# A change to a kernel

A Trainium2 kernel in Tile. Each change is traced through the code before it is run; then its result is given, and at the end why.

## The inputs

From the reference program:

~~~python
D_MODEL = 1024
BATCH = 1
SEQ = 2048
DEPTH = 1
CHUNK = 64
D_SSM = D_MODEL // 2
SSM_GROUP = 16
N_SSM_GROUPS = D_SSM // SSM_GROUP
SSM_STATE = 64
D_RWKV = D_MODEL // 2
RWKV_HEAD = 64
N_RWKV_HEADS = D_RWKV // RWKV_HEAD
DECAY_LORA = 64
AAA_LORA = 64
GATE_LORA = 128
D_RWKV_IN = 3 * D_RWKV + GATE_LORA + DECAY_LORA + AAA_LORA
D_IN = D_SSM + D_RWKV_IN + 2 * D_MODEL
D_FF = 4 * D_MODEL
RMS_EPS = 1e-6
GN_EPS = 64e-5
L2_EPS = 1e-12
MIN_NEG_REAL = -1e-4
kernel_name = "hybrid_s5_rwkv7_gated_block"
_first_inputs = setup_inputs
_narrow_inputs = setup_inputs
~~~

The reference program's inputs, by name, type and shape:

~~~text
x: float32 [1, 2048, 1024]
norm1_g: float32 [1, 1024]
w_in: float32 [1, 1024, 4352]
lam_re: float32 [1, 32, 64]
lam_im: float32 [1, 32, 64]
log_dt: float32 [1, 32]
b_re: float32 [1, 32, 64, 16]
b_im: float32 [1, 32, 64, 16]
c_re: float32 [1, 32, 16, 64]
c_im: float32 [1, 32, 16, 64]
d_skip: float32 [1, 512]
w_glu: float32 [1, 512, 512]
b_glu: float32 [1, 512]
mu_rwkv: float32 [1, 1792]
w0: float32 [1, 512]
w2: float32 [1, 64, 512]
a0: float32 [1, 512]
a2: float32 [1, 64, 512]
g2: float32 [1, 128, 512]
k_k: float32 [1, 512]
k_a: float32 [1, 512]
r_k: float32 [1, 8, 64]
lnx_g: float32 [1, 512]
lnx_b: float32 [1, 512]
w_branch: float32 [1, 1024, 1024]
w_out: float32 [1, 1024, 1024]
norm2_g: float32 [1, 1024]
w_ff1: float32 [1, 1024, 4096]
w_ff2: float32 [1, 4096, 1024]
norm_f_g: float32 [1024]
~~~

## The kernel

This version passes the check below. Parts that the changes do not touch are left out, as marked.

~~~python
import math
from contextlib import ExitStack
import numpy as np
import concourse.bass as bass
import concourse.tile as tile
from concourse import mybir
from concourse._compat import with_exitstack
F32 = mybir.dt.float32
F32R = mybir.dt.float32r
U32 = mybir.dt.uint32
I32 = mybir.dt.int32
ACTF = mybir.ActivationFunctionType
ALU = mybir.AluOpType
PSUM = bass.MemoryType.PSUM
DRAM = bass.MemoryType.DRAM
S = 2048
DM = 1024
NK = DM // 128
WT = 512
NW = S // WT
KAPPA = math.exp(-0.5)
VEC = ["norm1_g", "mu_rwkv", "norm2_g", "b_glu", "w0", "a0", "k_k", "k_a", "r_k", "lnx_g", "lnx_b"]
VEC_N = {"norm1_g": 8, "mu_rwkv": 14, "norm2_g": 8}
VOFF = {}
# ... lines 25 to 28 left out
NVEC = _o
CST = [("ident", 128), ("r7", 16), ("bo", 128), ("bo64", 128), ("cent", 128), ("msi", 128),
       ("lvl", 320), ("i64", 64), ("rst", 512)]
COFF = {}
# ... lines 33 to 36 left out
NCST = _o
NCST_A = 144
def shape_constants():
    c = np.zeros((128, NCST), np.float32)
    def put(n, a):
        o, w = COFF[n]
        c[:, o:o + w] = a
# ... lines 44 to 58 left out
    put("rst", np.tile((np.arange(128) % 64 != 0).astype(np.float32), 4)[None, :])
    return np.concatenate([c, lv[0].astype(np.float32)], 1)
NCST_T = NCST + 64
def weave(main, *others, ratio=1):
    others = [g for g in others if g is not None]
    for _ in main:
        for _ in range(ratio):
            for g in list(others):
                if next(g, StopIteration) is StopIteration:
                    others.remove(g)
    for g in others:
        for _ in g:
            pass
def robin(*gens):
    gens = [g for g in gens if g is not None]
    live = [g for g in gens if not getattr(g, "side", False)]
    while live:
        for g in list(gens):
            if next(g, StopIteration) is StopIteration:
                gens.remove(g)
                if g in live:
                    live.remove(g)
class Side:
    side = True
    def __init__(self, g):
        self.g = g
    def __next__(self):
        return next(self.g)
    def __iter__(self):
        return self
class Late:
    def __init__(self, n=1):
        self.q, self.n = [], n
    def put(self, f):
        self.q.append(f)
        while len(self.q) > self.n:
            self.q.pop(0)()
    def flush(self):
        while self.q:
            self.q.pop(0)()
def mm3(nc, ps, wh, wl, xh, xl, start, stop):
    nc.tensor.matmul(ps, wh, xl, start=start, stop=False)
    nc.tensor.matmul(ps, wl, xh, start=False, stop=False)
    nc.tensor.matmul(ps, wh, xh, start=False, stop=stop)
class Net:
    pass
def split_const(x, n):
    parts = []
    for i in range(n):
        if i < n - 1:
            m, e = math.frexp(x)
            p = math.ldexp(round(m * 512), e - 9)
        else:
            p = x
        parts.append(p)
        x -= p
    return parts
def rms_scale(nc, pool, K, xt, name, sq):
    ss = pool.tile([128, 1], F32, tag="ss", name=f"ss{name}")
    nc.scalar.activation(sq, xt, ACTF.Square, accum_out=ss)
    rs = pool.tile([128, 1], F32, tag="rs", name=f"rs{name}")
    nc.gpsimd.tensor_scalar(rs, ss, 1.0 / DM, 1e-6, op0=ALU.mult, op1=ALU.add)
    rq = pool.tile([128, 1], F32, tag="rq", name=f"rq{name}")
    nc.gpsimd.tensor_tensor(rq, rs, K.mhalf, op=ALU.pow)
    return rq
def s5_stream(tc, nc, K, io, u_d, z_d, pool, ps):
    NP = 2
    st = pool.tile([128, 32], F32, name="lam")
    nc.sync.dma_start(st, io["lam"])
    ldt = pool.tile([128, 16], F32, name="ldt")
    for e in range(2):
        nc.sync.dma_start(ldt[64 * e:64 * e + 64, :], io["ldt"][e:e + 1, :].partition_broadcast(64))
    bc = pool.tile([128, 4, 16, 16], F32, name="bc")
    nc.sync.dma_start(bc, io["bc"])
    dsk = pool.tile([128, 512], F32, name="dsk")
    nc.sync.dma_start(dsk, io["dsk"].partition_broadcast(128))
    yield
    def t16(n):
        return pool.tile([128, 16], F32, name=n)
    V = nc.vector
# ... lines 139 to 141 left out
    MAGIC = 12582912.0
    en, er, ep, ex = t16("en"), t16("er"), t16("ep"), t16("ex")
    ei = [pool.tile([128, 16], I32, name=f"ei{i}") for i in range(2)]
# ... lines 145 to 148 left out
        V.tensor_scalar(en, en, MAGIC, None, op0=ALU.add)
        V.tensor_scalar(en, en, MAGIC, None, op0=ALU.subtract)
# ... lines 151 to 156 left out
        V.tensor_scalar(ep, ep, 1.0, None, op0=ALU.add)
        V.tensor_scalar(ex, en, -126.0, 127.0, op0=ALU.max, op1=ALU.min)
        V.tensor_tensor(en, en, ex, op=ALU.subtract)
# ... lines 160 to 167 left out
    V.tensor_tensor(al, lr, dt, op=ALU.mult)
    V.tensor_tensor(th, li, dt, op=ALU.mult)
    exp16(mag, al)
    kq, r0 = t16("kq"), t16("r0")
    V.tensor_scalar(kq, th, 1.0 / (2.0 * math.pi), None, op0=ALU.mult)
    V.tensor_scalar(kq, kq, MAGIC, None, op0=ALU.add)
    V.tensor_scalar(kq, kq, MAGIC, None, op0=ALU.subtract)
# ... lines 175 to 185 left out
    PW = pool.tile([128, 2, 9, 16], F32, name="PW")
    PR = pool.tile([128, 2, 9, 16], F32, name="PR")
    A8 = pool.tile([128, 2, 16, 16], F32, name="A8")
    NI = pool.tile([128, 2, 16, 16], F32, name="NI")
# ... lines 190 to 194 left out
    def cmul(orr, oi, ar, ai, br, bi):
        V.tensor_tensor(c1, ai, bi, op=ALU.mult)
        V.tensor_tensor(c2, ai, br, op=ALU.mult)
        V.tensor_tensor(orr, ar, br, op=ALU.mult)
        V.tensor_tensor(oi, ar, bi, op=ALU.mult)
        V.tensor_tensor(orr, orr, c1, op=ALU.subtract)
        V.tensor_tensor(oi, oi, c2, op=ALU.add)
# ... lines 202 to 213 left out
    V.tensor_tensor(den, lr, lr, op=ALU.mult)
    V.tensor_tensor(c1, li, li, op=ALU.mult)
    V.tensor_tensor(den, den, c1, op=ALU.add)
    V.reciprocal(den, den)
    V.tensor_scalar(xm1, PW[:, 0, 1, :], 1.0, None, op0=ALU.subtract)
    V.tensor_tensor(c1, xm1, lr, op=ALU.mult)
    V.tensor_tensor(c2, PW[:, 1, 1, :], li, op=ALU.mult)
    V.tensor_tensor(c1, c1, c2, op=ALU.add)
    V.tensor_tensor(qr, c1, den, op=ALU.mult)
    V.tensor_tensor(c1, PW[:, 1, 1, :], lr, op=ALU.mult)
    V.tensor_tensor(c2, xm1, li, op=ALU.mult)
    V.tensor_tensor(c1, c1, c2, op=ALU.subtract)
    V.tensor_tensor(qi, c1, den, op=ALU.mult)
    bb = pool.tile([128, 2, 16, 16], F32, name="bb")
    t256 = pool.tile([128, 16, 16], F32, tag="tg", name="t256")
# ... lines 229 to 236 left out
    CB = pool.tile([128, 2, NP, 2, 16], F32, name="CB")
    FB = pool.tile([128, 2, NP, 2, 8, 16], F32, name="FB")
    X = pool.tile([128, 2, NP, 257], F32, name="X")
    TZ = pool.tile([128, 8, 2 * NP, 16], F32, name="TZ")
# ... lines 241 to 245 left out
    def s5ps(n):
        return ps.tile([128, 512], F32, tag="s5", name=n)
    def prev_x(c0):
        return X[:, :, :, c0:c0 + 128]
    for q in range(16 // NP):
# ... lines 251 to 253 left out
        ut = pool.tile([128, 2, 8, fw], F32, tag="ut", name=f"ut{q}")
        for hf in range(2):
            nc.sync.dma_start(ut[:, hf], u_d.rearrange("(h c t) f -> h c t f", h=2, t=8)[hf, :, :, f0:f0 + fw])
        G = pool.tile([128, 2, NP, 8, 16], F32, tag="G", name=f"G{q}")
        tg = pool.tile([128, NP, 8, 16], F32, tag="tg", name=f"tg{q}")
        shp = [128, NP, 8, 16]
        def pw(a, i, lo):
            return a[:, i, lo:lo + 8, p0:p0 + NP].rearrange("p t g -> p g t").unsqueeze(3).to_broadcast(shp)
        def mb(a, i):
            return a[:, i, p0:p0 + NP, :].unsqueeze(2).to_broadcast(shp)
        V.tensor_tensor(G[:, 0], pw(PR, 0, 1), mb(bb, 0), op=ALU.mult)
        V.tensor_tensor(tg, pw(PR, 1, 1), mb(bb, 1), op=ALU.mult)
        V.tensor_tensor(G[:, 0], G[:, 0], tg, op=ALU.subtract)
        V.tensor_tensor(G[:, 1], pw(PR, 0, 1), mb(bb, 1), op=ALU.mult)
        V.tensor_tensor(tg, pw(PR, 1, 1), mb(bb, 0), op=ALU.mult)
# ... lines 269 to 273 left out
        F0 = pool.tile([128, 2, NP, 8, 16], F32, tag="F0", name=f"F0{q}")
        V.tensor_tensor(F0[:, 0], pw(PW, 0, 1), mb(bc, 2), op=ALU.mult)
        V.tensor_tensor(tg, pw(PW, 1, 1), mb(bc, 3), op=ALU.mult)
        V.tensor_tensor(F0[:, 0], F0[:, 0], tg, op=ALU.subtract)
        V.tensor_tensor(F0[:, 1], pw(PW, 1, 1), mb(bc, 2), op=ALU.mult)
        V.tensor_tensor(tg, pw(PW, 0, 1), mb(bc, 3), op=ALU.mult)
# ... lines 280 to 292 left out
        E = pool.tile([128, 2, NP, 128], F32, tag="E", name=f"E{q}")
# ... lines 294 to 299 left out
        KK = pool.tile([128, 2 * NP, 16], F32, tag="KK", name=f"KK{q}")
# ... lines 301 to 306 left out
        ug = pool.tile([128, 2, 2 * NP, 8, 16], F32, tag="ug", name=f"ug{q}")
# ... lines 308 to 310 left out
        uT = pool.tile([128, 2 * NP, 256], F32, tag="uT", name=f"uT{q}")
        for half in range(NP):
# ... lines 313 to 328 left out
        XB = X[:, :, :, 1:257].rearrange("p r g (b i) -> p r g b i", i=16)
        m1 = pool.tile([128, 2, NP, 16], F32, tag="m1", name=f"m1{q}")
        m2 = pool.tile([128, 2, NP, 16], F32, tag="m2", name=f"m2{q}")
        def cof(a, ri, k, n):
            return a[:, ri, k, p0:p0 + NP].unsqueeze(2).to_broadcast([128, NP, n])
        def caxpy(dst, src, k, n, d1, d2):
            for ri in range(2):
                V.tensor_tensor(d1[:, ri, :, 0:n], src[ri], cof(A8, 0, k, n), op=ALU.mult)
                V.tensor_tensor(d2[:, ri, :, 0:n], src[1 - ri], cof(NI, ri, k, n), op=ALU.mult)
            V.tensor_tensor(d1[:, :, :, 0:n], d1[:, :, :, 0:n], d2[:, :, :, 0:n], op=ALU.add)
            V.tensor_tensor(dst, dst, d1[:, :, :, 0:n], op=ALU.add)
# ... lines 340 to 347 left out
        f1 = pool.tile([128, 15, 15], F32, tag="f1", name=f"f1{q}")
        f2 = pool.tile([128, 15, 15], F32, tag="f2", name=f"f2{q}")
        for g in range(NP):
            for ri in range(2):
                def pwb(a, r):
                    return a[:, r, 0:15, p0 + g].unsqueeze(1).to_broadcast([128, 15, 15])
                def car(r):
                    return XB[:, r, g, 0:15, 15:16].to_broadcast([128, 15, 15])
# ... lines 356 to 361 left out
        zt = pool.tile([128, 2, 8, fw], F32, tag="ut", name=f"zt{q}")
# ... lines 363 to 378 left out
def phase_a(tc, nc, K, io, u_d, pm_d, h_d, z_d):
    with ExitStack() as st:
        hpool = st.enter_context(tc.tile_pool(name="a_h", bufs=1))
        psm = st.enter_context(tc.tile_pool(name="a_psm", bufs=4, space=PSUM))
        pss = st.enter_context(tc.tile_pool(name="a_pss", bufs=4, space=PSUM))
        HH = [hpool.tile([128, NK, S // 2], F32R, name=f"hh{i}") for i in range(2)]
        HL = [hpool.tile([128, NK, S // 2], F32R, name=f"hl{i}") for i in range(2)]
        g1 = K.vec("norm1_g")
        with ExitStack() as s2:
            np_ = s2.enter_context(tc.tile_pool(name="a_n", bufs=2))
            wuh = np_.tile([128, 4, NK, 128], F32R, name="wuh", bufs=1)
            wul = np_.tile([128, 4, NK, 128], F32R, name="wul", bufs=1)
            def norm_window(w):
                xn = []
                for i in range(4):
                    t = 4 * w + i
                    xt = np_.tile([128, DM], F32, tag="xt", name=f"xt{t}")
                    nc.sync.dma_start(xt, io["x"][128 * t:128 * t + 128, :])
                    xs = np_.tile([128, DM], F32, tag="xn", name=f"xn{t}", bufs=5)
# ... lines 398 to 402 left out
                for k in range(NK):
                    pt = pss.tile([128, 512], F32, tag="s5", name=f"pt{w}_{k}")
# ... lines 405 to 414 left out
            def do_spill():
                while spill:
                    w = spill.pop(0)
                    o = 512 * (w % 2)
                    nc.sync.dma_start(h_d[0, w], HH[w // 2][:, :, o:o + 512].bitcast(F32))
                    nc.sync.dma_start(h_d[1, w], HL[w // 2][:, :, o:o + 512].bitcast(F32))
            def u_half(h):
                late = Late()
                for t in range(8):
                    pu = psm.tile([128, 512], F32, tag="mm", name=f"u{h}_{t}")
# ... lines 425 to 433 left out
                    us = np_.tile([128, 512], F32, tag="us", name=f"us{h}_{t}")
# ... lines 435 to 439 left out
            def wu_load():
                for m in range(4):
                    wr = np_.tile([128, NK, 128], F32, tag="wur", name=f"wur{m}")
                    nc.sync.dma_start(wr, io["win"][m])
                    nc.vector.tensor_copy(wuh[:, m], wr)
                    nc.gpsimd.tensor_tensor(wul[:, m], wr, wuh[:, m], op=ALU.subtract)
                    yield
            weave(norm_window(0))
            weave(norm_window(1), wu_load())
            def rest():
                yield from norm_window(2)
                yield from norm_window(3)
# ... lines 452 to 454 left out
        wp = st.enter_context(tc.tile_pool(name="a_w", bufs=2))
        sp = st.enter_context(tc.tile_pool(name="a_s5", bufs=1))
        mu = K.vec("mu_rwkv")
        om = wp.tile([128, 14], F32, name="om", bufs=1)
        nc.vector.tensor_scalar(om, mu, -1.0, 1.0, op0=ALU.mult, op1=ALU.add)
        def load(m):
            wr = wp.tile([128, NK, 128], F32, tag="wr", name=f"wr{m}")
            nc.sync.dma_start(wr, io["win"][m])
            wh = wp.tile([128, NK, 128], F32R, tag="wh", name=f"wh{m}")
            wl = wp.tile([128, NK, 128], F32R, tag="wl", name=f"wl{m}")
            nc.scalar.copy(wh, wr)
            nc.gpsimd.tensor_tensor(wl, wr, wh, op=ALU.subtract)
            return wh, wl
        def dense():
            nxt = load(4)
            late = Late()
            for m in range(4, 18):
# ... lines 472 to 476 left out
                for w in range(NW):
                    pp = psm.tile([128, 512], F32, tag="mm", name=f"p{m}_{w}")
# ... lines 479 to 484 left out
                    sg = wp.tile([128, 512], F32, tag="sg", name=f"sg{m}_{w}", bufs=3)
# ... lines 486 to 491 left out
                    if w < NW - 1:
                        last = wp.tile([128, 1], F32, tag="lc", name=f"lc{m}_{w}")
# ... lines 494 to 499 left out
def phase_b(tc, nc, K, io, pm_d, ob_d, h_d, gt_d):
    V, A, P, T = nc.vector, nc.scalar, nc.gpsimd, nc.tensor
    NS = S // 128
    with ExitStack() as st:
        cp = st.enter_context(tc.tile_pool(name="b_c", bufs=1))
        ep = st.enter_context(tc.tile_pool(name="b_e", bufs=1))
        xp = st.enter_context(tc.tile_pool(name="b_x", bufs=3))
        ip = st.enter_context(tc.tile_pool(name="b_i", bufs=1))
        gw = st.enter_context(tc.tile_pool(name="b_w", bufs=1))
        psd = st.enter_context(tc.tile_pool(name="b_pd", bufs=2, space=PSUM))
        psg = st.enter_context(tc.tile_pool(name="b_pg", bufs=2, space=PSUM))
        psi = st.enter_context(tc.tile_pool(name="b_pi", bufs=2, space=PSUM))
        psc = st.enter_context(tc.tile_pool(name="b_pc", bufs=1, space=PSUM))
        psy = st.enter_context(tc.tile_pool(name="b_py", bufs=1, space=PSUM))
        ct = cp.tile([128, NCST_T], F32, name="cstb")
        nc.sync.dma_start(ct, io["cst"])
        def cst(n):
            o, w = COFF[n]
            return ct[:, o:o + w]
# ... lines 519 to 525 left out
        lora = cp.tile([128, 512], F32, name="lora")
        nc.sync.dma_start(lora, io["lora"])
        g2 = cp.tile([128, 512], F32, name="g2")
# ... lines 529 to 531 left out
        ika = cp.tile([128, 4], F32, name="ika")
        V.tensor_scalar(ika, k_a, -1.0, 1.0, op0=ALU.mult, op1=ALU.add)
        geps = cp.tile([128, 1], F32, name="geps")
        P.memset(geps, 64e-5)
        cmid = cp.tile([128, 4, 2 * NS + 1], F32, name="cmid")
        eend = cp.tile([128, 4, 2 * NS + 1], F32, name="eend")
        gam = cp.tile([128, 4, 2 * NS + 1], F32, name="gam")
        P.memset(eend, 0.0)
        SB = [cp.tile([128, 4, 128], F32, name=f"SB{i}") for i in range(2)]
        for t in SB:
            P.memset(t, 0.0)
        def gps(n):
            return psg.tile([128, 512], F32, tag="g", name=n)
        D = [dict() for _ in range(NS)]
        def load(s):
            d = D[s]
            for i, n in enumerate(("rm", "km", "vm")):
                d[n] = xp.tile([128, 4, 128], F32, tag=n, name=f"{n}{s}", bufs=3 if n == "vm" else 2)
                nc.sync.dma_start(d[n], pm_d[512 * i:512 * i + 512, 128 * s:128 * s + 128].rearrange(
                    "(h p) t -> p h t", p=128))
            d["xl"] = ep.tile([128, 2, 128], F32, tag="xl", name=f"xl{s}", bufs=2)
            nc.sync.dma_start(d["xl"], pm_d[1536:1792, 128 * s:128 * s + 128].rearrange("(h p) t -> p h t", p=128))
        def fl(a):
            return a.rearrange("p h t -> p (h t)")
        def elem(s):
# ... lines 557 to 562 left out
            def tmp(n):
                return ep.tile([128, 4, 128], F32, tag=n, name=f"{n}{s}")
            A.activation(xl[0:64, 1, :], xl[0:64, 1, :], ACTF.Tanh)
            sg = xp.tile([128, 128], F32, tag="sgx", name=f"sgx{s}", bufs=3)
# ... lines 567 to 575 left out
            sig, aa = tmp("sig"), xp.tile([128, 4, 128], F32, tag="aa", name=f"aa{s}", bufs=2)
# ... lines 577 to 605 left out
            for h in range(4):
                kf = ep.tile([128, 128], F32, tag=f"kf{h}", name=f"kf{s}_{h}")
# ... lines 608 to 612 left out
            AR = xp.tile([128, 4, 2, 128], F32, tag="AR", name=f"AR{s}")
# ... lines 614 to 635 left out
            kt = xp.tile([128, 4, 128], F32, tag="kt", name=f"kt{s}", bufs=2)
            V.tensor_tensor(fl(kt), fl(km), fl(e3), op=ALU.mult)
            d["kt"] = kt
            bv = xp.tile([128, 4, 128], F32, tag="bv", name=f"bv{s}", bufs=3)
# ... lines 640 to 642 left out
        def inv(s):
            d = D[s]
            AR, bt, kt, vm = d["AR"], d["bt"], d["kt"], d["vm"]
            VU = ip.tile([128, 2, 512], F32, tag="VU", name=f"VU{s}", bufs=2)
            KB = ip.tile([128, 2, 512], F32, tag="KB", name=f"KB{s}", bufs=2)
            TM = [ip.tile([128, 4, 2, 2, 64], F32, tag=f"TM{c}", name=f"TM{c}_{s}", bufs=2) for c in range(2)]
# ... lines 649 to 662 left out
            Y = ip.tile([128, 8, 64], F32, tag="Y", name=f"Y{s}", bufs=2)
            X = ip.tile([128, 8, 64], F32, tag="X", name=f"X{s}", bufs=1)
# ... lines 665 to 697 left out
            MV = ip.tile([128, 512], F32, tag="MV", name=f"MV{s}", bufs=2)
# ... lines 699 to 702 left out
        def levels(s, bs):
            d = D[s]
            TM, X, Y = d["TM"], d["X"], d["Y"]
            for b in bs:
                pp = psi.tile([128, 512], F32, tag="i", name=f"P{s}_{b}")
                for c in range(2):
                    tc_ = slice(64 * c, 64 * c + 64)
                    for h in range(8):
                        T.matmul(pp[tc_, 64 * h:64 * h + 64], TM[c][tc_, h // 2, h % 2, 0, :], X[tc_, h, :],
                                 start=True, stop=True)
                Ps = ip.tile([128, 8, 64], F32, tag="Ps", name=f"Ps{s}_{b}", bufs=2)
                A.copy(Ps.rearrange("p h t -> p (h t)"), pp)
                yield
                dp = psi.tile([128, 512], F32, tag="i", name=f"D{s}_{b}")
                for c in range(2):
                    tc_ = slice(64 * c, 64 * c + 64)
                    for h in range(8):
                        T.matmul(dp[tc_, 64 * h:64 * h + 64], Ps[tc_, h, :], Y[tc_, h, :], start=True, stop=True)
                V.copy_predicated(Y, lvl[b].unsqueeze(1).to_broadcast([128, 8, 64]),
                                  dp.rearrange("p (h t) -> p h t", h=8))
# ... lines 723 to 725 left out
        def chain(s):
            d = D[s]
            AR, VU, KB, TM, Y, MV = d["AR"], d["VU"], d["KB"], d["TM"], d["Y"], d["MV"]
            yp = psy.tile([128, 512], F32, tag="y", name=f"y{s}")
            for c in range(2):
                n = 2 * s + c
                tc_ = slice(64 * c, 64 * c + 64)
                S0, S1 = SB[n % 2], SB[(n + 1) % 2]
                rp = psc.tile([128, 512], F32, tag="c", name=f"R{n}")
                for h in range(4):
                    T.matmul(rp[tc_, 128 * h:128 * h + 128], AR[:, h, 0, tc_], S0[:, h, :], start=True, stop=True)
                R = ip.tile([128, 512], F32, tag="R", name=f"Rs{n}", bufs=2)
                V.tensor_tensor(R[tc_, :], rp[tc_, :], MV[tc_, :], op=ALU.add)
                yield
                up = psc.tile([128, 512], F32, tag="c", name=f"U{n}")
                for h in range(8):
                    T.matmul(up[tc_, 64 * h:64 * h + 64], Y[tc_, h, :], R[tc_, 64 * h:64 * h + 64],
                             start=True, stop=True)
                A.copy(VU[tc_, c, :], up[tc_, :])
                yield
                if n < 2 * NS - 1:
                    sp = psc.tile([128, 512], F32, tag="c", name=f"S{n}")
                    for h in range(4):
                        for e in range(2):
                            o = 128 * h + 64 * e
                            T.matmul(sp[64 * e:64 * e + 64, 64 * h:64 * h + 64], KB[:, c, o:o + 64],
                                     VU[:, c, o:o + 64], start=True, stop=True)
                for h in range(4):
                    for e in range(2):
                        er = slice(64 * e, 64 * e + 64)
                        o = 128 * h + 64 * e
                        yo = yp[er, 128 * h + 64 * c:128 * h + 64 * c + 64]
                        T.matmul(yo, S0[:, h, er], AR[:, h, 1, tc_], start=True, stop=False)
                        T.matmul(yo, VU[:, c, o:o + 64], TM[c][:, h, e, 1, :], start=False, stop=True)
                if n < 2 * NS - 1:
                    for e in range(2):
                        er = slice(64 * e, 64 * e + 64)
                        V.tensor_tensor(S1[er, :, er], S0[er, :, er],
                                        sp[er, 0:256].rearrange("p (h t) -> p h t", h=4), op=ALU.add)
# ... lines 765 to 767 left out
            ys = ip.tile([128, 512], F32, tag="ys", name=f"ys{s}", bufs=2)
            A.copy(ys, yp)
            y2 = ip.tile([128, 512], F32, tag="y2", name=f"y2{s}")
            A.activation(y2, yp, ACTF.Square)
            yield
            vp = gps(f"var{s}")
            T.matmul(vp, bo64, y2, start=True, stop=True)
            A.activation(y2, vp, ACTF.Sqrt, bias=geps)
            yield
            V.reciprocal(y2[:, 0:256], y2[:, 0:256])
# ... lines 778 to 782 left out
            for h in range(4):
                T.matmul(gp[:, 128 * h:128 * h + 128], g2[:, 128 * h:128 * h + 128], d["sgx"], start=True, stop=True)
            bv = d["bv"]
            for h in range(4):
                hs = slice(128 * h, 128 * h + 128)
                V.tensor_scalar(ys[:, hs], ys[:, hs], lg[:, h:h + 1], lb[:, h:h + 1], op0=ALU.mult, op1=ALU.add)
            P.tensor_tensor(ys, ys, fl(bv), op=ALU.add)
            yield
# ... lines 791 to 794 left out
        def gates():
            late = Late()
            def loadw(m):
                wr = gw.tile([128, NK, 128], F32, tag="wr", name=f"gwr{m}")
                nc.sync.dma_start(wr, io["win"][18 + m % 16])
                wh = gw.tile([128, NK, 128], F32R, tag="wh", name=f"gwh{m}", bufs=2)
                wl = gw.tile([128, NK, 128], F32R, tag="wl", name=f"gwl{m}", bufs=2)
                A.copy(wh, wr)
                P.tensor_tensor(wl, wr, wh, op=ALU.subtract)
                return wh, wl
            nxt = None
            for w in range(NW):
                hs = []
                for k in range(NK):
                    r = []
                    for i in range(2):
                        t = gw.tile([128, 512], F32R, tag=f"h{i}{k}", name=f"gh{w}_{i}{k}")
                        nc.sync.dma_start(t.bitcast(F32), h_d[i, w, :, k, :])
                        r.append(t)
                    hs.append(r)
                if nxt is None:
                    nxt = loadw(0)
                for _ in range(5):
                    yield
                for m in range(16):
                    wh, wl = nxt
                    j = 16 * w + m
                    if j + 1 < 16 * NW:
                        nxt = loadw(j + 1)
                    pp = psd.tile([128, 512], F32, tag="d", name=f"gp{j}")
                    for k in range(NK):
                        mm3(nc, pp, wh[:, k], wl[:, k], hs[k][0], hs[k][1], k == 0, k == NK - 1)
                        if k % 2 and k < NK - 1:
                            yield
                    sg = gw.tile([128, 512], F32, tag="sg", name=f"gs{j}", bufs=2)
                    A.copy(sg, pp)
                    late.put(lambda m=m, w=w, sg=sg: nc.sync.dma_start(
                        gt_d[128 * m:128 * m + 128, 512 * w:512 * w + 512], sg))
                    yield
            late.flush()
        gg = Side(gates())
        for i in range(NS + 2):
            robin(elem(i) if i < NS else None, gg,
                  chain(i - 2) if i >= 2 else None,
                  inv(i - 1) if 0 <= i - 1 < NS else None)
        for _ in gg:
            pass
def phase_c(tc, nc, K, io, z_d, oa_d, ob_d, gt_d, x1_d):
    V, A, P, T = nc.vector, nc.scalar, nc.gpsimd, nc.tensor
    with ExitStack() as st:
        psm = st.enter_context(tc.tile_pool(name="c_m", bufs=8, space=PSUM))
        wp = st.enter_context(tc.tile_pool(name="c_w", bufs=1))
        wbh = wp.tile([128, 8, NK, 128], F32R, name="wbh")
        wbl = wp.tile([128, 8, NK, 128], F32R, name="wbl")
        def bank(n):
            return psm.tile([128, 512], F32, tag="m", name=n)
        def load_wbr():
            for f in range(8):
                wr = wp.tile([128, NK, 128], F32, tag="wr", name=f"wbr{f}", bufs=2)
                nc.sync.dma_start(wr, io["wbr"][f])
                A.copy(wbh[:, f], wr)
                P.tensor_tensor(wbl[:, f], wr, wbh[:, f], op=ALU.subtract)
                yield
        op = st.enter_context(tc.tile_pool(name="c_o", bufs=1))
        def loado(w):
            r = []
            ts = slice(512 * w, 512 * w + 512)
            for i, src in enumerate((oa_d, ob_d)):
                t = op.tile([128, 4, 512], F32, tag="or", name=f"or{w}_{i}", bufs=2)
                nc.sync.dma_start(t, src[:, ts].rearrange("(k p) t -> p k t", p=128))
                r.append(t)
            return r
        def splito(w, r):
            oh = op.tile([128, 8, 512], F32R, tag="oh", name=f"oh{w}")
            ol = op.tile([128, 8, 512], F32R, tag="ol", name=f"ol{w}")
            cur[:] = [oh, ol]
            for k in range(8):
                A.copy(oh[:, k], r[k // 4][:, k % 4])
                V.tensor_tensor(ol[:, k], r[k // 4][:, k % 4], oh[:, k], op=ALU.subtract)
                yield
        cur = []
        with ExitStack() as s2:
            gp = s2.enter_context(tc.tile_pool(name="c_g", bufs=2))
            wgh = gp.tile([128, 4, 512], F32R, name="wgh", bufs=1)
            wgl = gp.tile([128, 4, 512], F32R, name="wgl", bufs=1)
            bg = K.vec("b_glu")
            def loadz(w):
                zs = []
                for i in range(4):
                    zt = gp.tile([128, 512], F32, tag="zt", name=f"zt{w}_{i}", bufs=8)
                    nc.sync.dma_start(zt, z_d[512 * w + 128 * i:512 * w + 128 * i + 128, :])
                    zs.append(zt)
                return zs
            def tr(w, zs):
                z32 = gp.tile([128, 4, 512], F32, tag="z32", name=f"z32{w}")
                zh = gp.tile([128, 4, 512], F32R, tag="zh", name=f"zh{w}")
                zl = gp.tile([128, 4, 512], F32R, tag="zl", name=f"zl{w}")
                for k in range(4):
                    pt = bank(f"zt{w}_{k}")
                    for i in range(4):
                        T.transpose(pt[:, 128 * i:128 * i + 128], zs[i][:, 128 * k:128 * k + 128], K.ident)
                    A.copy(zh[:, k], pt)
                    V.tensor_copy(z32[:, k], pt)
                    P.tensor_tensor(zl[:, k], z32[:, k], zh[:, k], op=ALU.subtract)
                return z32, zh, zl
            late = Late()
            def glu():
                zs = loadz(0)
                wr = [wp.tile([128, NK, 128], F32, tag="wr", name=f"wgr{k}", bufs=2) for k in range(2)]
# ... lines 904 to 908 left out
                for k in range(4):
                    A.copy(wgh[:, k], wr[k // 2][:, k % 2])
                    V.tensor_tensor(wgl[:, k], wr[k // 2][:, k % 2], wgh[:, k], op=ALU.subtract)
                yield
                for w in range(NW):
                    z32, zh, zl = zc
                    for m in range(4):
                        pp = bank(f"g{w}_{m}")
                        for k in range(4):
                            ws = slice(128 * m, 128 * m + 128)
                            mm3(nc, pp, wgh[:, k, ws], wgl[:, k, ws], zh[:, k], zl[:, k], k == 0, k == 3)
                        sg = gp.tile([128, 512], F32, tag="sg", name=f"sg{w}_{m}", bufs=3)
                        A.activation(sg, pp, ACTF.Sigmoid, bias=bg[:, m:m + 1])
                        V.tensor_tensor(sg, sg, z32[:, m], op=ALU.mult)
                        late.put(lambda w=w, m=m, sg=sg: nc.sync.dma_start(
                            oa_d[128 * m:128 * m + 128, 512 * w:512 * w + 512], sg))
                        if m == 1 and w + 1 < NW:
                            zc = tr(w + 1, nz)
                            if w + 2 < NW:
                                nz = loadz(w + 2)
                        if w == NW - 1:
                            if m == 0:
                                sp = splito(0, loado(0))
                            for _ in range(2):
                                next(sp)
                        yield
            weave(glu(), load_wbr())
            late.flush()
        xp = st.enter_context(tc.tile_pool(name="c_x", bufs=2))
        def loadg(f, w):
            ts = slice(512 * w, 512 * w + 512)
            r = []
            for i in range(2):
                t = xp.tile([128, 512], F32, tag=f"g{i}", name=f"g{i}_{w}_{f}", bufs=2)
                nc.sync.dma_start(t, gt_d[1024 * i + 128 * f:1024 * i + 128 * f + 128, ts])
                r.append(t)
            return r
        def loadw(n, k):
            wr = xp.tile([128, 512], F32, tag="wor", name=f"wor{n}_{k}", bufs=2)
            nc.sync.dma_start(wr, io["wout"][n % 2, k])
            wh = xp.tile([128, 512], F32R, tag="woh", name=f"woh{n}_{k}", bufs=3)
            wl = xp.tile([128, 512], F32R, tag="wol", name=f"wol{n}_{k}", bufs=3)
            A.copy(wh, wr)
            P.tensor_tensor(wl, wr, wh, op=ALU.subtract)
            return wh, wl
        late = Late(4)
        gts = loadg(0, 0)
        for w in range(NW):
# ... lines 957 to 959 left out
            mh = [xp.tile([128, 512], F32R, tag=f"mh{f}", name=f"mh{w}_{f}", bufs=1) for f in range(8)]
            ml = [xp.tile([128, 512], F32R, tag=f"ml{f}", name=f"ml{w}_{f}", bufs=1) for f in range(8)]
            wq = []
            for f in range(8):
                g = gts
                if f < 7 or w + 1 < NW:
                    gts = loadg((f + 1) % 8, w + (f + 1) // 8)
                for i in range(2):
                    pp = bank(f"b{w}_{f}_{i}")
                    for k in range(4):
                        kk = 4 * i + k
                        mm3(nc, pp, wbh[:, f, kk], wbl[:, f, kk], oh[:, kk], ol[:, kk], k == 0, k == 3)
                    A.activation(g[i], g[i], ACTF.Sigmoid)
                    V.tensor_tensor(g[i], g[i], pp, op=ALU.mult)
                P.tensor_tensor(g[0], g[0], g[1], op=ALU.add)
                A.copy(mh[f], g[0])
                V.tensor_tensor(ml[f], g[0], mh[f], op=ALU.subtract)
                if f == 3:
                    late.flush()
                if f >= 6:
                    wq.append(loadw(0, f - 6))
            sp = splito(w + 1, raw) if w + 1 < NW else iter(())
            for n in range(2):
                po = [bank(f"o{w}_{n}_{i}") for i in range(4)]
                xs = []
                for k in range(8):
                    wh, wl = wq.pop(0)
                    j = 8 * n + k + 2
                    if j < 16:
                        wq.append(loadw(j // 8, j % 8))
                    next(sp, None)
                    if k == 4:
                        late.flush()
                    if k >= 4:
                        i = k - 4
                        t0 = 512 * w + 128 * i
                        xt = xp.tile([128, 512], F32, tag="xt", name=f"xt{w}_{n}_{i}", bufs=4)
                        nc.sync.dma_start(xt, io["x"][t0:t0 + 128, 512 * n:512 * n + 512])
                        xs.append(xt)
                    for i in range(4):
                        mm3(nc, po[i], mh[k][:, 128 * i:128 * i + 128], ml[k][:, 128 * i:128 * i + 128], wh, wl,
                            k == 0, k == 7)
                for i in range(4):
                    t0 = 512 * w + 128 * i
                    V.tensor_tensor(xs[i], xs[i], po[i], op=ALU.add)
                    late.put(lambda t0=t0, n=n, xt=xs[i]: nc.sync.dma_start(
                        x1_d[t0:t0 + 128, 512 * n:512 * n + 512], xt))
        late.flush()
def phase_d(tc, nc, K, io, x1_d, out):
    V, A, P, T = nc.vector, nc.scalar, nc.gpsimd, nc.tensor
    HS = S // 2
    NT = HS // 128
    FB = 2
    NF = 32
    with ExitStack() as st:
        ps1 = st.enter_context(tc.tile_pool(name="d_1", bufs=4, space=PSUM))
        ps2 = st.enter_context(tc.tile_pool(name="d_2", bufs=4, space=PSUM))
        hp = st.enter_context(tc.tile_pool(name="d_h", bufs=1))
        wp = st.enter_context(tc.tile_pool(name="d_w", bufs=2))
        xp = st.enter_context(tc.tile_pool(name="d_x", bufs=2))
        g2 = K.vec("norm2_g")
        nfg = hp.tile([128, DM], F32, name="nfg")
        nc.sync.dma_start(nfg, io["nfg"].partition_broadcast(128))
        def load1(m):
            wr = wp.tile([128, NK, 128], F32, tag="w1r", name=f"w1r{m}", bufs=1)
            nc.sync.dma_start(wr, io["w1"][m % NF])
            wh = wp.tile([128, NK, 128], F32R, tag="w1h", name=f"w1h{m}")
            wl = wp.tile([128, NK, 128], F32R, tag="w1l", name=f"w1l{m}")
            A.copy(wh, wr)
            P.tensor_tensor(wl, wr, wh, op=ALU.subtract)
            return wh, wl
        def load2(m):
            wr = wp.tile([128, DM], F32, tag="w2r", name=f"w2r{m}", bufs=1)
            nc.sync.dma_start(wr, io["w2"][m % NF])
            wh = wp.tile([128, DM], F32R, tag="w2h", name=f"w2h{m}", bufs=3)
            wl = wp.tile([128, DM], F32R, tag="w2l", name=f"w2l{m}", bufs=3)
            A.copy(wh, wr)
            V.tensor_tensor(wl, wr, wh, op=ALU.subtract)
            return wh, wl
        n1 = load1(0)
        for half in range(2):
            acc = []
            hh = [hp.tile([128, NK, 512], F32R, tag=f"hh{i}", name=f"hh{half}_{i}") for i in range(2)]
            hl = [hp.tile([128, NK, 512], F32R, tag=f"hl{i}", name=f"hl{half}_{i}") for i in range(2)]
            for wi in range(2):
                xn = []
                for i in range(4):
                    t = 4 * wi + i
                    ac = hp.tile([128, DM], F32, tag=f"acc{t}", name=f"acc{half}_{t}")
                    r0 = half * HS + 128 * t
                    nc.sync.dma_start(ac, x1_d[r0:r0 + 128, :])
                    xs = xp.tile([128, DM], F32, tag="xn", name=f"dxn{half}_{t}", bufs=4)
                    rq = rms_scale(nc, xp, K, ac, f"d{half}_{t}", xs)
                    V.tensor_scalar(xs, ac, rq, None, op0=ALU.mult)
                    acc.append(ac)
                    xn.append(xs)
                for k in range(NK):
                    pt = ps2.tile([128, 512], F32, tag="2", name=f"dpt{half}_{wi}_{k}")
                    for i in range(4):
                        T.transpose(pt[:, 128 * i:128 * i + 128], xn[i][:, 128 * k:128 * k + 128], K.ident)
                    A.activation(hh[wi][:, k], pt, ACTF.Copy, scale=g2[:, k:k + 1])
                    V.scalar_tensor_tensor(hl[wi][:, k], pt, g2[:, k:k + 1], hh[wi][:, k], op0=ALU.mult,
                                           op1=ALU.subtract)
            def ff1(m):
                nonlocal n1
                wh, wl = n1
                gm = half * NF + m
                if gm + 1 < 2 * NF:
                    n1 = load1(gm + 1)
                mh = hp.tile([128, HS], F32R, tag=f"mh{m % (2 * FB)}", name=f"mh{gm}")
                ml = hp.tile([128, HS], F32R, tag=f"ml{m % (2 * FB)}", name=f"ml{gm}")
                for wi in range(2):
                    pp = ps1.tile([128, 512], F32, tag="1", name=f"f{gm}_{wi}")
                    for k in range(NK):
                        mm3(nc, pp, wh[:, k], wl[:, k], hh[wi][:, k], hl[wi][:, k], k == 0, k == NK - 1)
                    r = xp.tile([128, 512], F32, tag="r", name=f"r{gm}_{wi}")
                    A.activation(r, pp, ACTF.Relu)
                    ws = slice(512 * wi, 512 * wi + 512)
                    P.tensor_tensor(r, r, r, op=ALU.mult)
                    A.copy(mh[:, ws], r)
                    V.tensor_tensor(ml[:, ws], r, mh[:, ws], op=ALU.subtract)
                return mh, ml
            def ff2(mids, ws2, last):
                for t in range(NT):
                    tsl = slice(128 * t, 128 * t + 128)
                    for n in range(2):
                        ns = slice(512 * n, 512 * n + 512)
                        pp = ps2.tile([128, 512], F32, tag="2", name=f"s{half}_{t}_{n}")
                        for j in range(FB):
                            mm3(nc, pp, mids[j][0][:, tsl], mids[j][1][:, tsl], ws2[j][0][:, ns], ws2[j][1][:, ns],
                                j == 0, j == FB - 1)
                        V.tensor_tensor(acc[t][:, ns], acc[t][:, ns], pp, op=ALU.add)
                    if last:
                        jk = xp.tile([128, DM], F32, tag="xn", name=f"jk{half}_{t}", bufs=4)
                        rq = rms_scale(nc, xp, K, acc[t], f"e{half}_{t}", jk)
                        V.scalar_tensor_tensor(acc[t], acc[t], rq, nfg, op0=ALU.mult, op1=ALU.mult)
                        r0 = half * HS + 128 * t
                        nc.sync.dma_start(out[r0:r0 + 128, :], acc[t])
            NB = NF // FB
            prev = None
            for b in range(NB):
                mids = [ff1(b * FB + j) for j in range(FB)]
                if prev is not None:
                    ff2(*prev, False)
                prev = (mids, [load2(half * NF + b * FB + j) for j in range(FB)])
            ff2(*prev, True)
def setup(tc, nc, st, io):
    K = Net()
    cp = st.enter_context(tc.tile_pool(name="glob", bufs=1))
    ca = cp.tile([128, NCST_A], F32, name="csta")
    nc.sync.dma_start(ca, io["cst"][:, 0:NCST_A])
    vec = cp.tile([128, NVEC], F32, name="vec")
    nc.sync.dma_start(vec, io["vec"])
    K.ident = ca[:, 0:128]
    K.r7 = ca[:, 128:144]
    K.mhalf = cp.tile([128, 1], F32, name="mhalf")
    nc.gpsimd.memset(K.mhalf, -0.5)
    K.vec = lambda n: vec[:, VOFF[n]:VOFF[n] + VEC_N.get(n, 4)]
    return K
def lay_out(inputs):
# ... lines 1120 to 1122 left out
    def cols(a):
        return a.reshape(-1, 128).T
    o["x"] = c(f["x"].reshape(S, DM))
    o["vec"] = c(np.concatenate([cols(f[n].reshape(-1)) for n in VEC], 1))
    o["win"] = c(f["w_in"][0].reshape(8, 128, 34, 128).transpose(2, 1, 0, 3))
    o["wglu"] = c(f["w_glu"][0].reshape(4, 128, 512).transpose(1, 0, 2))
    o["wbr"] = c(f["w_branch"][0].reshape(8, 128, 8, 128).transpose(2, 1, 0, 3))
    o["wout"] = c(f["w_out"][0].reshape(8, 128, 2, 512).transpose(2, 0, 1, 3))
    o["w1"] = c(f["w_ff1"][0].reshape(8, 128, 32, 128).transpose(2, 1, 0, 3))
    o["w2"] = c(f["w_ff2"][0].reshape(32, 128, 1024))
    o["lam"] = c(np.concatenate([cols(f["lam_re"].reshape(-1)), cols(f["lam_im"].reshape(-1))], 1))
    o["ldt"] = c(f["log_dt"].reshape(16, 2).T)
    o["dsk"] = c(f["d_skip"].reshape(1, 512))
    def ep(a):
        return a.reshape(16, 128, 16).transpose(1, 0, 2)
# ... lines 1138 to 1140 left out
    o["g2"] = c(f["g2"][0])
    o["nfg"] = c(f["norm_f_g"].reshape(1, DM))
    o["cst"] = shape_constants()
    return o
@with_exitstack
def tile_hybrid_block(ctx: ExitStack, tc: tile.TileContext, io: dict, out: bass.AP):
    nc = tc.nc
    dp = ctx.enter_context(tc.tile_pool(name="dram", bufs=1, space=DRAM))
    u_d = dp.tile([S, 512], F32, name="u_d")
    pm_d = dp.tile([1792, S], F32, name="pm_d")
    gt_d = dp.tile([2 * DM, S], F32, name="gt_d")
    h_d = dp.tile([2, NW, 128, NK, WT], F32, name="h_d")
    z_d = dp.tile([S, 512], F32, name="z_d")
    ob_d = dp.tile([512, S], F32, name="ob_d")
    oa_d = dp.tile([512, S], F32, name="oa_d")
    x1_d = dp.tile([S, DM], F32, name="x1_d")
    with tc.manual_schedule():
        K = setup(tc, nc, ctx, io)
        phase_a(tc, nc, K, io, u_d, pm_d, h_d, z_d)
        phase_b(tc, nc, K, io, pm_d, ob_d, h_d, gt_d)
        phase_c(tc, nc, K, io, z_d, oa_d, ob_d, gt_d, x1_d)
        phase_d(tc, nc, K, io, x1_d, out)
_OUTS = [((S, DM), 'float32')]
def kernel(**inputs):
    import concourse.bacc as _bacc
    from concourse.bass_utils import run_bass_kernel_spmd as _run
    nc = _bacc.Bacc("TRN2", target_bir_lowering=False, num_devices=1)
    laid = lay_out(inputs)
    arrays, io = {}, {}
    for name, a in laid.items():
        arrays[f"in_{name}_dram"] = a
        io[name] = nc.dram_tensor(f"in_{name}_dram", a.shape, mybir.dt.from_np(a.dtype), kind="ExternalInput").ap()
    out = nc.dram_tensor("out_0_dram", _OUTS[0][0], F32, kind="ExternalOutput").ap()
    with tile.TileContext(nc) as tc:
        tile_hybrid_block(tc, io, out)
    r = _run(nc, [arrays], core_ids=[0])
    return r.results[0]["out_0_dram"].reshape(1, S, DM)
~~~

## The check

Each version is built for the chip and then run in the instruction-level simulator with its race detector on. The run must end, and the outputs must be finite and agree with the reference within bounds. A version can fail by a data race, a semaphore race, a deadlock, NaN or inf, wrong values, a read of memory that it has not written, or a refusal by the build. The simulator fills memory that was never written with NaN and refuses most reads of bytes that still belong to an earlier tile. Tile gives a tile its slot at its first write; tiles of one tag take their slots in the order in which the code first writes them, while other ready work may be reordered; a deadlock over slots is found when the kernel is built.

## Change 1, to the kernel above

~~~diff
--- before.py
+++ after.py
@@ -976,8 +976,8 @@
                 V.tensor_tensor(ml[f], g[0], mh[f], op=ALU.subtract)
                 if f == 3:
                     late.flush()
-                if f >= 6:
-                    wq.append(loadw(0, f - 6))
+                if f in (4, 5):
+                    wq.append(loadw(0, f - 4))
             sp = splito(w + 1, raw) if w + 1 < NW else iter(())
             for n in range(2):
                 po = [bank(f"o{w}_{n}_{i}") for i in range(4)]
@@ -1036,49 +1036,60 @@
             A.copy(wh, wr)
             V.tensor_tensor(wl, wr, wh, op=ALU.subtract)
             return wh, wl
-        n1 = load1(0)
-        for half in range(2):
-            acc = []
-            hh = [hp.tile([128, NK, 512], F32R, tag=f"hh{i}", name=f"hh{half}_{i}") for i in range(2)]
-            hl = [hp.tile([128, NK, 512], F32R, tag=f"hl{i}", name=f"hl{half}_{i}") for i in range(2)]
+        def norm(half, hh, hl):
             for wi in range(2):
+                hh.append(hp.tile([128, NK, 512], F32R, tag=f"hh{wi}", name=f"hh{half}_{wi}"))
+                hl.append(hp.tile([128, NK, 512], F32R, tag=f"hl{wi}", name=f"hl{half}_{wi}"))
                 xn = []
                 for i in range(4):
                     t = 4 * wi + i
-                    ac = hp.tile([128, DM], F32, tag=f"acc{t}", name=f"acc{half}_{t}")
                     r0 = half * HS + 128 * t
-                    nc.sync.dma_start(ac, x1_d[r0:r0 + 128, :])
                     xs = xp.tile([128, DM], F32, tag="xn", name=f"dxn{half}_{t}", bufs=4)
-                    rq = rms_scale(nc, xp, K, ac, f"d{half}_{t}", xs)
-                    V.tensor_scalar(xs, ac, rq, None, op0=ALU.mult)
-                    acc.append(ac)
-                    xn.append(xs)
+                    nc.sync.dma_start(xs, x1_d[r0:r0 + 128, :])
+                    jk = xp.tile([128, DM], F32, tag="jk", name=f"jk{half}_{t}", bufs=1)
+                    rq = rms_scale(nc, xp, K, xs, f"d{half}_{t}", jk)
+                    xn.append((xs, rq))
+                yield
+                for i in range(4):
+                    A.activation(xn[i][0], xn[i][0], ACTF.Copy, scale=xn[i][1])
+                    if i % 2:
+                        yield
                 for k in range(NK):
                     pt = ps2.tile([128, 512], F32, tag="2", name=f"dpt{half}_{wi}_{k}")
                     for i in range(4):
-                        T.transpose(pt[:, 128 * i:128 * i + 128], xn[i][:, 128 * k:128 * k + 128], K.ident)
+                        T.transpose(pt[:, 128 * i:128 * i + 128], xn[i][0][:, 128 * k:128 * k + 128], K.ident)
                     A.activation(hh[wi][:, k], pt, ACTF.Copy, scale=g2[:, k:k + 1])
                     V.scalar_tensor_tensor(hl[wi][:, k], pt, g2[:, k:k + 1], hh[wi][:, k], op0=ALU.mult,
                                            op1=ALU.subtract)
-            def ff1(m):
-                nonlocal n1
-                wh, wl = n1
-                gm = half * NF + m
-                if gm + 1 < 2 * NF:
-                    n1 = load1(gm + 1)
-                mh = hp.tile([128, HS], F32R, tag=f"mh{m % (2 * FB)}", name=f"mh{gm}")
-                ml = hp.tile([128, HS], F32R, tag=f"ml{m % (2 * FB)}", name=f"ml{gm}")
-                for wi in range(2):
-                    pp = ps1.tile([128, 512], F32, tag="1", name=f"f{gm}_{wi}")
-                    for k in range(NK):
-                        mm3(nc, pp, wh[:, k], wl[:, k], hh[wi][:, k], hl[wi][:, k], k == 0, k == NK - 1)
-                    r = xp.tile([128, 512], F32, tag="r", name=f"r{gm}_{wi}")
-                    A.activation(r, pp, ACTF.Relu)
-                    ws = slice(512 * wi, 512 * wi + 512)
-                    P.tensor_tensor(r, r, r, op=ALU.mult)
-                    A.copy(mh[:, ws], r)
-                    V.tensor_tensor(ml[:, ws], r, mh[:, ws], op=ALU.subtract)
-                return mh, ml
+                    if k % 2:
+                        yield
+        late = Late(1)
+        nxt = [load1(0)]
+        def half_block(half, hh, hl, nrm, tail):
+            def mid(m):
+                return (hp.tile([128, HS], F32R, tag=f"mh{m % (2 * FB)}", name=f"mh{half}_{m}"),
+                        hp.tile([128, HS], F32R, tag=f"ml{m % (2 * FB)}", name=f"ml{half}_{m}"))
+            def more(m):
+                gm = half * NF + m + 1
+                if gm < 2 * NF:
+                    nxt.append(load1(gm))
+            def ff1(m, wi, w1, md):
+                wh, wl = w1
+                pp = ps1.tile([128, 512], F32, tag="1", name=f"f{half}_{m}_{wi}")
+                for k in range(NK):
+                    mm3(nc, pp, wh[:, k], wl[:, k], hh[wi][:, k], hl[wi][:, k], k == 0, k == NK - 1)
+                r = xp.tile([128, 512], F32, tag="r", name=f"r{half}_{m}_{wi}")
+                A.activation(r, pp, ACTF.Relu)
+                ws = slice(512 * wi, 512 * wi + 512)
+                P.tensor_tensor(r, r, r, op=ALU.mult)
+                A.copy(md[0][:, ws], r)
+                V.tensor_tensor(md[1][:, ws], r, md[0][:, ws], op=ALU.subtract)
+            def fin(t):
+                jk = xp.tile([128, DM], F32, tag="jk", name=f"fj{half}_{t}", bufs=1)
+                rq = rms_scale(nc, xp, K, acc[t], f"e{half}_{t}", jk)
+                V.scalar_tensor_tensor(acc[t], acc[t], rq, nfg, op0=ALU.mult, op1=ALU.mult)
+                r0 = half * HS + 128 * t
+                late.put(lambda r0=r0, a=acc[t]: nc.sync.dma_start(out[r0:r0 + 128, :], a))
             def ff2(mids, ws2, last):
                 for t in range(NT):
                     tsl = slice(128 * t, 128 * t + 128)
@@ -1089,20 +1100,60 @@
                             mm3(nc, pp, mids[j][0][:, tsl], mids[j][1][:, tsl], ws2[j][0][:, ns], ws2[j][1][:, ns],
                                 j == 0, j == FB - 1)
                         V.tensor_tensor(acc[t][:, ns], acc[t][:, ns], pp, op=ALU.add)
-                    if last:
-                        jk = xp.tile([128, DM], F32, tag="xn", name=f"jk{half}_{t}", bufs=4)
-                        rq = rms_scale(nc, xp, K, acc[t], f"e{half}_{t}", jk)
-                        V.scalar_tensor_tensor(acc[t], acc[t], rq, nfg, op0=ALU.mult, op1=ALU.mult)
+                    if last and t:
+                        fin(t - 1)
+                    yield
+                if last:
+                    fin(NT - 1)
+            acc = []
+            prev = None
+            for b in range(NF // FB):
+                ms = [b * FB + j for j in range(FB)]
+                mids = [mid(m) for m in ms]
+                if b == 0:
+                    w1 = [nxt.pop(0)]
+                    for m in ms[1:]:
+                        more(m - 1)
+                        w1.append(nxt.pop(0))
+                    for j, m in enumerate(ms):
+                        ff1(m, 0, w1[j], mids[j])
+                        for _ in range(2 if j == 0 else 9):
+                            next(nrm, None)
+                    for j, m in enumerate(ms):
+                        ff1(m, 1, w1[j], mids[j])
+                        if j == FB - 1:
+                            more(m)
+                    for t in range(NT):
+                        acc.append(hp.tile([128, DM], F32, tag=f"acc{t}", name=f"acc{half}_{t}"))
                         r0 = half * HS + 128 * t
-                        nc.sync.dma_start(out[r0:r0 + 128, :], acc[t])
-            NB = NF // FB
-            prev = None
-            for b in range(NB):
-                mids = [ff1(b * FB + j) for j in range(FB)]
+                        nc.sync.dma_start(acc[t], x1_d[r0:r0 + 128, :])
+                else:
+                    for j, m in enumerate(ms):
+                        w1 = nxt.pop(0)
+                        more(m)
+                        for wi in range(2):
+                            ff1(m, wi, w1, mids[j])
                 if prev is not None:
-                    ff2(*prev, False)
-                prev = (mids, [load2(half * NF + b * FB + j) for j in range(FB)])
-            ff2(*prev, True)
+                    if b < NF // FB - 1:
+                        for _ in ff2(*prev, False):
+                            pass
+                    else:
+                        ws2 = [load2(half * NF + ms[0])]
+                        for _ in ff2(*prev, False):
+                            next(tail, None)
+                        ws2.append(load2(half * NF + ms[1]))
+                        for _ in ff2(mids, ws2, True):
+                            next(tail, None)
+                if b < NF // FB - 1:
+                    prev = (mids, [load2(half * NF + m) for m in ms])
+        hs = [([], []), ([], [])]
+        n0 = norm(0, *hs[0])
+        n1 = norm(1, *hs[1])
+        for _ in range(7):
+            next(n0)
+        half_block(0, *hs[0], n0, n1)
+        half_block(1, *hs[1], n1, iter(()))
+        late.flush()
 def setup(tc, nc, st, io):
     K = Net()
     cp = st.enter_context(tc.tile_pool(name="glob", bufs=1))
~~~

### Trace

1. Hunks, in order.
 - Phase C: `loadw(0, …)` moves from f = 6, 7 to f = 4, 5. Tags `wor` (2), `woh`/`wol` (3).
 - Phase D head: a generator `norm` replaces the norm loop. It touches `hh{wi}`/`hl{wi}`, `xn` (4), the new tag `jk` (1), `ss`/`rs`/`rq` (2, the pool default) and PSUM tag `2`. The scaling moves from Vector to Scalar.
 - `half_block`: `mid`, `more`, `ff1` per (m, wi), and `fin`, with the store put into `late = Late(1)`.
 - `ff2` becomes a generator. `acc{t}` is now loaded in block b = 0, after ff1. The last block loads `w2` in two steps and interleaves the next half's norm as `tail`.
 - Driver: `n0`, `n1`, seven `next(n0)`, two `half_block` calls, one `late.flush()` at the end.

2. Phase C. `wq` receives k = 0 and k = 1 at f = 4, 5. In the n loops, 16 pops consume those two plus 14 appends (j = 2..15), so `wq` is empty at the end of each w. Two of three `woh` slots are live at f = 5, and the third is taken at n = 0, k = 0. `wor` has two slots, each freed by the Scalar copy and Pool subtract of its own load. This hunk only moves two loads earlier.

3. `norm` yields: 1 after the statistics, 2 in the scaling, 4 in the k loop, so 7 per wi and 14 in all. Seven `next(n0)` finish wi = 0 with `hh[0]`, `hl[0]` complete. In b = 0, `ff1(0, 0)` runs, then 2 nexts, then `ff1(1, 0)`, then 9 nexts; 7 + 2 + 9 = 18 ≥ 14, so `hh[1]` exists and is written before any `ff1(m, 1)`. For `n1`, `ff2(*prev, False)` yields 8 times and `ff2(mids, ws2, True)` 8 times, 16 ≥ 14. Half 1 therefore finds its lists filled, and `next(nrm, None)` on the finished generator is harmless.

4. Does `rq` with 2 slots stall when four are made before the first is read? Pool writes rq0, rq1, and rq2 waits for the Scalar scaling of tile 0. Scalar's order is Square 0..3, then scale 0. Square 2 and 3 need `ss` slots freed by Pool's rs0 and rs1, both ahead of rq2. Scale 0 needs only rq0. In b = 0 the two nexts put statistics and scale 0, 1 side by side, with no ff1 between them. No `A.copy(md…)` that depends on Pool's `r*r` then stands between the statistics and scale 0 on Scalar. Engine by engine there is no cycle.

5. Same question in the tail. Next 8 makes the wi = 1 statistics; before next 9 comes `load2` of the second weight, whose Scalar copy needs a DMA and a `w2h` slot, the latter released by matmuls of `ff2(*prev, False)`. No Pool work behind rq6 lies on that path. `fin(0)` comes between next 9 and next 10: its rq waits for scale 6, which follows its Square on Scalar and needs only rq6. The Vector multiply waits meanwhile, but scale 6 does not need Vector. It resolves.

6. Operands. `A.activation(…, ACTF.Copy, scale=xn[i][1])` takes a `[128,1]` SBUF scale; the Trainium skill's ScalarE page allows a per-partition pointer scale. The in-place output is the same bytes element for element. `hh`, `hl` of half 1 reuse single slots; their last half-0 readers are the `ff1(31, wi)` matmuls, emitted before either last-block `ff2`, so the tail's writes follow them. `jk` is one more [128, 1024] F32 tag, 4096 bytes per partition; the full pool total is not needed for what follows.

7. `w1` in b = 0: `nxt` holds load1(0); `more(0)` loads 1; both are popped. `load1` has two `w1h` slots, both in use. `more(1)` asks for a third only after `ff1(1, 1)` in code, so the slot of m = 0 is freed by matmuls already ahead. In half 1, `nxt` begins with load 32, appended by `more(31)`. The counts agree.

8. Accumulators. `acc{t}` comes from `hp`, bufs = 1, so half 1's `acc7` takes the very bytes of half 0's `acc7`. Its first write is `nc.sync.dma_start(acc[t], x1_d[…])` in half 1, b = 0. The old tile must first have been read by its store to `out`. Question: where is that store emitted?

9. `Late.put` appends and then pops while `len(self.q) > self.n`, here 1. Half 0:
 - `fin(0)`: queue [0], nothing emitted.
 - `fin(1)`: store 0 emitted, queue [1].
 - `fin(6)`: store 5 emitted, queue [6].
 - `fin(7)`, after the t loop: store 6 emitted, queue [7].
 `half_block(0, …)` returns with store 7 still a lambda in the queue. The next line is `half_block(1, …)`; `late.flush()` stands only after it. The next `late.put` is half 1's `fin(0)`, in its final block.

10. Half 1, b = 0 on the sync queue: loads of acc0..acc6 wait for stores 0..6, all emitted earlier, and proceed. The load of `acc7` waits for the release of half 0's `acc7`, whose last reader is store 7. Store 7 is emitted only at `late.put` in half 1's `fin(0)`, on the same sync queue, behind the `acc7` load and behind every `w1r` and `w2r` load of blocks 1 to 15. In code order the load waits on a store queued behind it: a cycle within one queue.

11. Could store 7 be hoisted? Its data dependency is only half 0's final multiply, so a scheduler free to reorder the sync queue could issue it first. The kernel runs inside `with tc.manual_schedule():`, and `Late` has a purpose only if emission order is issue order. Phase C's printed code fits this: `if k == 4: late.flush()` stands just before the `xt` loads that reuse the stored slots. The old phase D emitted each store at once, before the second half's `acc` loads, so this hazard is new.

12. Corruption instead of a stall? The release depends on all accessors of the old tile, store 7 among them, so the new write is held rather than let through.

13. Weighing. The norm interleave, the weight queues and the phase C move close. The one fault is the withheld store of half 0's `acc7`: its single slot is wanted by a load ahead of that store on the same queue. Under code order this is certain, and the build's slot allocation should meet it. The remaining doubt is whether ready stores may overtake on the sync queue. The forecast is a deadlock over the `acc7` slot.

Verdict before the run: it deadlocks (chance of passing: 12 in 100).

### Result

The version deadlocked.

~~~text
DeadlockException: Deadlock detected!
Tile acc1_7_23880 (needed by I-23881, InstDMACopy from kernel.py::1129) is waiting for a slot of tag 'acc7' of pool 'd_h' (bufs=1); all of that tag's slots are held by acc0_7_19181.
If the tiles on a line above must be live at the same time, raise bufs= for their tag or give some of them another tag.
  line 1225, in kernel: with tile.TileContext(nc) as tc:
~~~

## Trying a fix

Steps 8 to 10 found this fault: the message's `acc1_7_23880` is half 1's `acc7`, its `InstDMACopy` I-23881 the load, and the holder `acc0_7_19181` the tile of withheld store 7. With `bufs=1`, that store must be emitted between the two `half_block` calls.

~~~diff
--- before.py
+++ after.py
@@ -1153,4 +1153,5 @@
             next(n0)
         half_block(0, *hs[0], n0, n1)
+        late.flush()
         half_block(1, *hs[1], n1, iter(()))
         late.flush()
~~~

The flush empties the one queued lambda, so store 7 of half 0 precedes the second `acc7` load and waits only for its own final multiply. No tile or space is added. Half 1 keeps its last flush. The build had already walked half 0 and its tail, and half 1 repeats that pattern with an empty tail. What remains is a race or a wrong value that the deadlock hid, which seems unlikely. Chance of passing: 92 in 100.

The patched version passed the check.

The pass confirms that store 7 of half 0, once emitted between the halves, frees the slot. The patch cures the fault and keeps the deferral otherwise. The weight loads that `half_block(1, …)` emits now stand behind that store on the sync queue. A flush after `fin(NT - 1)` would do the same, so the store need not be emitted exactly between the two calls; it must be emitted before the second `acc7` load. The phase C move was not tested alone, and the patched version was not run on a chip.

## Why change 1 failed

The rule that decides the case is printed with the check: a tile gets its slot at its first write. With `bufs=1`, that write must therefore wait for the previous holder's last reader. Here both are DMAs on the sync queue, which keeps code order, so the reader must come before the write in code order. On different engines a reader that is later in code order can still free a slot, as in step 4, where `rq2` waits for scale 0. The old code met this by itself: under `if last:` it issued each store to `out` at once, so none was left over when the second half loaded its accumulators.

On a chip. The build stops while the instructions are being ordered, so no program exists and nothing reaches a chip.

The trace in hindsight. Steps 8 to 10 decided it, and they hold.

Step 11 inferred from `manual_schedule` and from how `Late` is used that store 7 cannot overtake the load. The result bears that out: the build found no such order. It also bears out step 12, that the new write is held and not let through.

The conclusions of steps 2 to 7 are consistent with the patched version, which keeps all that code and adds only the flush. The trace named no second fault, and the run showed none.

To carry over. When a change defers the last read of a tile through a queue that keeps n entries, count what is still queued when the next loop trip first writes a tile of the same tag. An entry that reads the tile whose slot that write takes must be flushed before the write where both go on one queue that keeps code order, or where the read would stand behind work that waits for the write.
